# Rescheduling at phase boundaries in a raw-semaphore transformer block: output stores, first gated-projection turn, bias row, residual and first convolution order, and extra PE matmuls

A Trainium2 kernel in raw Bass, reviewed for correctness before it was run.

## The reference

~~~python
import math
import jax, jax.numpy as jnp
from jax import lax
import numpy as np
D_MODEL = 2048
BATCH = 1
SEQ = 256
DEPTH = 1
CHUNK = 64
EPS = 1e-6
GMLP_BLOCK = 128
GMLP_WIDTH = D_MODEL // 2
GMLP_GROUPS = 8
GMLP_GROUP_DIM = GMLP_WIDTH // GMLP_GROUPS
HEAD_DIM = 64
N_Q_HEADS = 16
N_KV_HEADS = 4
GQA_GROUP = N_Q_HEADS // N_KV_HEADS
WINDOW = 128
WINDOW_CHUNKS = WINDOW // CHUNK
Q_WIDTH = N_Q_HEADS * HEAD_DIM
KV_WIDTH = N_KV_HEADS * HEAD_DIM
N_BUCKETS = 32
MAX_DISTANCE = 128
D_FF = 4 * D_MODEL
CONV_WIDTH = 3
OFF_U = 0
OFF_V = OFF_U + GMLP_WIDTH
OFF_Q = OFF_V + GMLP_WIDTH
OFF_K = OFF_Q + Q_WIDTH
OFF_KV = OFF_K + KV_WIDTH
OFF_GA = OFF_KV + KV_WIDTH
OFF_GB = OFF_GA + D_MODEL
IN_COLS = OFF_GB + D_MODEL
kernel_name = "hybrid_gmlp_swa_sink_block"
def rms_norm(x, g):
    xf = x.astype(jnp.float32)
    y = xf * lax.rsqrt(jnp.mean(xf * xf, axis=-1, keepdims=True) + EPS)
    return (y * g.astype(jnp.float32)).astype(x.dtype)
def layer_norm(x, g, b):
    xf = x.astype(jnp.float32)
    mu = jnp.mean(xf, axis=-1, keepdims=True)
    var = jnp.mean(jnp.square(xf - mu), axis=-1, keepdims=True)
    y = (xf - mu) * lax.rsqrt(var + EPS)
    return (y * g.astype(jnp.float32) + b.astype(jnp.float32)).astype(x.dtype)
def t5_bucket(rel):
    nb = N_BUCKETS // 2
    ret = (rel > 0).astype(jnp.int32) * nb
    n = jnp.abs(rel)
    max_exact = nb // 2
    nf = jnp.maximum(n, 1).astype(jnp.float32)
    large = max_exact + (jnp.log(nf / max_exact) / math.log(MAX_DISTANCE / max_exact)
                         * (nb - max_exact)).astype(jnp.int32)
    large = jnp.minimum(large, nb - 1)
    return ret + jnp.where(n < max_exact, n, large)
def gmlp_branch(u, v, ln_v_g, ln_v_b, w_spatial, b_spatial):
    b, s, _ = v.shape
    v = layer_norm(v, ln_v_g, ln_v_b)
    vb = v.reshape(b, s // GMLP_BLOCK, GMLP_BLOCK, GMLP_GROUPS, GMLP_GROUP_DIM)
    pos = jnp.arange(GMLP_BLOCK)
    mask = (pos[None, :] // CHUNK) <= (pos[:, None] // CHUNK)
    ws = jnp.where(mask[None], w_spatial, jnp.zeros((), w_spatial.dtype))
    sp = jnp.einsum('gij,bnjgc->bnigc', ws, vb) + b_spatial.T[None, None, :, :, None]
    return u * sp.reshape(b, s, GMLP_WIDTH)
def swa_branch(q, k, v, rel_bias, sinks):
    b, s, _ = q.shape
    nc = s // CHUNK
    kw = WINDOW_CHUNKS * CHUNK
    qc = q.reshape(b, nc, CHUNK, N_KV_HEADS, GQA_GROUP, HEAD_DIM)
    pad = (WINDOW_CHUNKS - 1) * CHUNK
    def band(t):
        tp = jnp.pad(t, ((0, 0), (pad, 0), (0, 0)))
        tp = tp.reshape(b, nc + WINDOW_CHUNKS - 1, CHUNK, N_KV_HEADS, HEAD_DIM)
        parts = [tp[:, w:w + nc] for w in range(WINDOW_CHUNKS)]
        return jnp.concatenate(parts, axis=2)
    kb, vb = band(k), band(v)
    scores = jnp.einsum('bcqhgd,bckhd->bchgqk', qc, kb).astype(jnp.float32) / math.sqrt(HEAD_DIM)
    qi = jnp.arange(CHUNK)[:, None]
    kj = jnp.arange(kw)[None, :]
    rel = kj - pad - qi
    bias = rel_bias.astype(jnp.float32)[t5_bucket(rel)]
    bias = jnp.transpose(bias, (2, 0, 1)).reshape(N_KV_HEADS, GQA_GROUP, CHUNK, kw)
    scores = scores + bias[None, None]
    key_pos = jnp.arange(nc)[:, None] * CHUNK + jnp.arange(kw)[None, :] - pad
    valid = (key_pos >= 0)[None, :, None, None, None, :]
    scores = jnp.where(valid, scores, jnp.float32(-1e30))
    sink = sinks.astype(jnp.float32).reshape(N_KV_HEADS, GQA_GROUP)[None, None, :, :, None, None]
    m = jnp.maximum(jnp.max(scores, axis=-1, keepdims=True), sink)
    p = jnp.exp(scores - m)
    probs = p / (jnp.sum(p, axis=-1, keepdims=True) + jnp.exp(sink - m))
    out = jnp.einsum('bchgqk,bckhd->bcqhgd', probs.astype(v.dtype), vb)
    return out.reshape(b, s, Q_WIDTH)
def conv_ffn(h, w_up, conv_w, w_down):
    s = h.shape[1]
    up = h @ w_up
    upp = jnp.pad(up, ((0, 0), (CONV_WIDTH - 1, 0), (0, 0)))
    conv = sum(upp[:, i:i + s] * conv_w[i] for i in range(CONV_WIDTH))
    gate, val = conv[..., :D_FF], conv[..., D_FF:]
    return (jax.nn.gelu(gate, approximate=True) * val) @ w_down
def setup_inputs(seed: int = 0) -> dict:
    key = jax.random.key(seed)
    ks = jax.random.split(key, 20)
    f32 = jnp.float32
    nrm = lambda k, shp, sc: jax.random.normal(k, shp, f32) * sc
    return {
        "x": nrm(ks[0], (BATCH, SEQ, D_MODEL), 1.0),
        "ln_pre_mix": 1.0 + nrm(ks[1], (D_MODEL,), 0.05),
        "w_in": nrm(ks[2], (D_MODEL, IN_COLS), D_MODEL ** -0.5),
        "ln_v_g": 1.0 + nrm(ks[3], (GMLP_WIDTH,), 0.05),
        "ln_v_b": nrm(ks[4], (GMLP_WIDTH,), 0.02),
        "w_spatial": nrm(ks[5], (GMLP_GROUPS, GMLP_BLOCK, GMLP_BLOCK), GMLP_BLOCK ** -0.5),
        "b_spatial": 1.0 + nrm(ks[6], (GMLP_GROUPS, GMLP_BLOCK), 0.1),
        "rel_bias": nrm(ks[7], (N_BUCKETS, N_Q_HEADS), 0.2),
        "sinks": nrm(ks[8], (N_Q_HEADS,), 0.5),
        "w_a_out": nrm(ks[9], (GMLP_WIDTH, D_MODEL), GMLP_WIDTH ** -0.5),
        "w_b_out": nrm(ks[10], (Q_WIDTH, D_MODEL), Q_WIDTH ** -0.5),
        "w_o": nrm(ks[11], (D_MODEL, D_MODEL), D_MODEL ** -0.5),
        "ln_post_mix": 1.0 + nrm(ks[12], (D_MODEL,), 0.05),
        "ln_pre_ffn": 1.0 + nrm(ks[13], (D_MODEL,), 0.05),
        "w_up": nrm(ks[14], (D_MODEL, 2 * D_FF), D_MODEL ** -0.5),
        "conv_w": nrm(ks[15], (CONV_WIDTH, 2 * D_FF), CONV_WIDTH ** -0.5),
        "w_down": nrm(ks[16], (D_FF, D_MODEL), D_FF ** -0.5),
        "ln_post_ffn": 1.0 + nrm(ks[17], (D_MODEL,), 0.05),
    }
def reference(x, ln_pre_mix, w_in, ln_v_g, ln_v_b, w_spatial, b_spatial, rel_bias, sinks,
              w_a_out, w_b_out, w_o, ln_post_mix, ln_pre_ffn, w_up, conv_w, w_down,
              ln_post_ffn):
    for _ in range(DEPTH):
        h = rms_norm(x, ln_pre_mix)
        proj = h @ w_in
        z = jax.nn.gelu(proj[..., OFF_U:OFF_Q], approximate=True)
        u, v_sg = z[..., :GMLP_WIDTH], z[..., GMLP_WIDTH:]
        q = proj[..., OFF_Q:OFF_K]
        k = proj[..., OFF_K:OFF_KV]
        v = proj[..., OFF_KV:OFF_GA]
        gate_a = jax.nn.sigmoid(proj[..., OFF_GA:OFF_GB])
        gate_b = jax.nn.sigmoid(proj[..., OFF_GB:])
        y_a = gmlp_branch(u, v_sg, ln_v_g, ln_v_b, w_spatial, b_spatial) @ w_a_out
        y_b = swa_branch(q, k, v, rel_bias, sinks) @ w_b_out
        mix = (gate_a * y_a + gate_b * y_b) @ w_o
        x = x + rms_norm(mix, ln_post_mix)
        h2 = rms_norm(x, ln_pre_ffn)
        x = x + rms_norm(conv_ffn(h2, w_up, conv_w, w_down), ln_post_ffn)
    return x
_drawn_inputs = setup_inputs
def setup_inputs(seed=0):
    import zlib
    import numpy as np
    out = dict(_drawn_inputs(seed))
    spreads = {}
    factors = {'ln_v_b': 5.617, 'sinks': 8.0}
    for name, (base, spread) in spreads.items():
        noise = np.random.default_rng([zlib.crc32(name.encode()), seed]).standard_normal(out[name].shape)
        drawn = base * np.exp(spread * noise) if base else spread * noise
        out[name] = __import__('jax').numpy.asarray(drawn.astype(out[name].dtype))
    for name, factor in factors.items():
        out[name] = (out[name] * factor).astype(out[name].dtype)
    return out
~~~

## The kernel before

This version passed the check below.

Parts that the change does not touch are left out, as marked.

~~~python
import math
from contextlib import ExitStack
import concourse.bass as bass
from concourse import mybir
ALU = mybir.AluOpType
ACT = mybir.ActivationFunctionType
AX = mybir.AxisListType
F32 = mybir.dt.float32
F32R = mybir.dt.float32r
P = 128
S = 256
T = S // P
D = 2048
KD = D // P
GW = 1024
G8 = GW // P
CHUNK = 64
HD = 64
HQ = 16
HKV = 4
REP = HQ // HKV
QW = HQ * HD
KVW = HKV * HD
BUCKETS = 32
FF = 4 * D
EPS = 1e-6
OFF_V = GW
OFF_Q = 2 * GW
OFF_GA = OFF_Q + QW + 2 * KVW
REL = 192
UNIT = 2048
HALF = UNIT // 2
RAW = 4
RING = 4
GC = 256
SW = 1024
N_QKV = 0
N_VSG = N_QKV + 2 * 2 * (QW + 2 * KVW) // GC
N_U = N_VSG + KD
N_GATE = N_U + 2 * 2 * GW // GC
N_Y = N_GATE + 2 * 2 * 2 * D // GC
N_WO = N_Y + 2 * 2 * D // GC
N_UP = N_WO + 2 * KD
N_DOWN = N_UP + 2 * 2 * 2 * FF // GC
N_END = N_DOWN + 2 * FF // P
G_QKV = 0
G_U = G_QKV + (QW + 2 * KVW) // GC
G_GATE = G_U + GW // GC
G_Y = G_GATE + 2 * D // GC
G_UP = G_Y + 2 * D // GC
G_END = G_UP + 2 * FF // GC
def block_program(nc, x, ln_pre_mix, w_in, ln_v_g, ln_v_b, w_spatial, b_spatial, rel_bias, sinks, w_a_out, w_b_out,
# ... lines 53 to 55 left out
    bias_rows = nc.dram_tensor("bias_rows", (CHUNK, HQ * REL), F32, kind="Internal").ap()
# ... lines 57 to 59 left out
    with ExitStack() as ctx:
        def sb(name, shape, dt=F32):
            return ctx.enter_context(nc.sbuf_tensor(name, shape, dt))
        def sem(name):
            return ctx.enter_context(nc.semaphore(name))
# ... lines 65 to 132 left out
        ps = ctx.enter_context(nc.psum_tensor("ps", [P, 8, 512], F32))
# ... lines 134 to 196 left out
        MIX_IN, LNV, MIX_OUT, FFN_IN, FFN_OUT = 0, 2, 4, 6, 8
        SWEEP_MIX, SWEEP_FFN = 10, 14
        ZSUM, ZNEG = 18, 20
        WARM, WARM_OUT = 28, 29
        ROOT, RECIP = 32, 64
        MAX, TOP, SHIFT, SINKEXP, SUM, DEN, RDEN = range(7)
        ATT = (10, 9)
        SHIFTED = (6, 5)
        XC = 512
        CONV = 6
        YS = 3
# ... lines 208 to 213 left out
        def _(sp):
            def load(m, slot, src):
                if not (isinstance(m, int) and m == 0):
                    sp.wait_ge(lo_ready, 8 * m + (2 * slot - 6))
                dst = raw[:, slot, :].rearrange("p (k c) -> p k c", k=src.shape[1])
                sp.dma_start(dst, src).then_inc(raw_landed[slot], 16)
            for t in range(T):
                sp.dma_start(xn[:, t, :], x[t * P:(t + 1) * P, :]).then_inc(x_landed[t], 16)
            def units_a(m, w, c0, c1):
                for s in range(RAW):
                    load(m, s, w[:, s % 2 * 8:s % 2 * 8 + 8, bass.ds((c0, c1)[s // 2], GC)])
            def units_b(m, w, i, c0):
                for s in range(RAW):
                    load(m, s, w[:, bass.ds(8 * i + 2 * s, 2), c0:c0 + SW])
# ... lines 228 to 232 left out
            for base, turns, off in ((N_U // 8, GW // (2 * GC), 0), (N_GATE // 8, 2 * D // (2 * GC), OFF_GA)):
                with sp.Fori(0, turns) as i:
                    units_a(i + base, w_in, i * (2 * GC) + off, i * (2 * GC) + (off + GC))
            with sp.Fori(0, D // (2 * GC)) as i:
                for s in range(RAW):
                    load(i + N_Y // 8, s, (w_a_out, w_b_out)[s % 2][:, :, bass.ds(i * (2 * GC) + s // 2 * GC, GC)])
            for sweep in range(2):
                for i in range(KD // 8):
                    units_b(N_WO // 8 + sweep * (KD // 8) + i, w_o, i, sweep * SW)
            with sp.Fori(0, FF // GC) as i:
                units_a(i + N_UP // 8, w_up, i * GC, i * GC + FF)
            for sweep in range(2):
                with sp.Fori(0, FF // P // 8) as i:
                    units_b(i + (N_DOWN // 8 + sweep * (FF // P // 8)), w_down, i, sweep * SW)
            for t in range(T):
                for c in range(2):
                    sp.wait_ge(fin, 2 * t + c + 1)
                    sp.dma_start(out[t * P:(t + 1) * P, c * SW:(c + 1) * SW], x1[:, t, c * SW:(c + 1) * SW])\
                      .then_inc(out_stored, 16)
            sp.wait_ge(out_stored, 16 * 2 * T)
        @block.gpsimd
        def _(pool):
            pool.memset(stat[:, WARM:WARM + 1], 1.0).then_inc(warm_set, 1)
            pool.memset(ident[:], 0.0).then_inc(pool_done, 1)
            pool.wait_ge(pool_done, 1)
            pool.affine_select(out=ident[:], in_=ident[:], compare_op=ALU.not_equal, fill=1.0, base=0,
                               pattern=[[-1, P]], channel_multiplier=1).then_inc(ident_ready, 1)
            pool.memset(kT[:, :, 0:CHUNK], 0.0).then_inc(pool_done, 1)
            pool.memset(vT[:, :, 0:CHUNK], 0.0).then_inc(pool_done, 1)
# ... lines 262 to 267 left out
        def _(act):
            def split(m, h, fresh=False):
                act.wait_ge(raw_landed[h // 2], 16 * m + 16)
                if not fresh:
                    act.wait_ge(half_used, 8 * m + (h - RING + 1))
                act.activation(w_hi[:, h % RING, :], raw[:, h // 2, h % 2 * HALF:(h % 2 + 1) * HALF], ACT.Copy)\
                   .then_inc(hi_ready, 1)
            def split_xs(m, h, src):
                act.wait_ge(half_used, 8 * m + (h - RING + 1))
                act.activation(xs[:, h % RING, 0, :], src, ACT.Copy)
                split(m, h)
            def copy_out(g, bank, used):
                act.wait_ge(half_used, used)
                if not (isinstance(g, int) and g == 0):
                    act.wait_ge(summed, g)
                act.activation(lo_part, ps[:, bank:bank + 2, S:2 * S], ACT.Copy).then_inc(copied, 1)
            def split_rows(which, before, quarter):
                for k in range(4 * quarter, 4 * quarter + 4):
                    act.wait_ge(tr_done, before + k + 1)
# ... lines 287 to 294 left out
            def load_root_table(i):
                act.activation(stat[:, WARM_OUT + i:WARM_OUT + i + 1], stat[:, WARM:WARM + 1], ACT.Sqrt)
            act.dma_start(gnat[0:KD, 0, :], ln_pre_mix.rearrange("(k p) -> k p", p=P)).then_inc(small["gmix"], 16)
            act.dma_start(gnat[0:KD, 1, :], ln_pre_ffn.rearrange("(k p) -> k p", p=P)).then_inc(small["gffn"], 16)
            act.dma_start(relb[:], rel_bias).then_inc(small["relb"], 16)
            act.dma_start(onehot[:], bucket_onehot).then_inc(small["onehot"], 16)
# ... lines 301 to 320 left out
            for m in range(N_VSG // 8):
# ... lines 322 to 327 left out
                if m == 1:
                    act.wait_ge(bias_out, 1)
                    act.dma_start(bias_rows.rearrange("q (h r) -> h q r", h=HQ),
                                  biasrow[0:HQ].unsqueeze(1).broadcast_to([HQ, CHUNK, REL])).then_inc(bias_stored, 16)
                if m == 2:
                    act.wait_ge(bias_stored, 16)
# ... lines 334 to 350 left out
            act.activation(sink[:].rearrange("p (k a b) -> p k a b", a=2, b=2),
                           sink_nat[:].rearrange("p (k b a) -> p k a b", a=2, b=2), ACT.Copy).then_inc(sink_ready, 1)
            for h in range(8):
                split(m + 1, h)
            m = N_U // 8
            for h in range(4):
                split(m, h)
            act.wait_ge(half_used, N_U)
            for t in range(T):
                act.activation(zv[:, t, :], ps[:, 4 + 2 * t:6 + 2 * t, :], ACT.Gelu_apprx_tanh,
# ... lines 361 to 371 left out
            for h in range(8):
# ... lines 373 to 375 left out
                if h == 7:
                    copy_out(G_U + 2, 0, N_U + 12)
            def gate_turn(kv, n, first=False):
                j = 2 * kv + n
                m = j + N_GATE // 8
# ... lines 381 to 391 left out
                act.activation(z_st, zv[:, :, bass.ds(j * P, P)], ACT.Copy)
                act.activation(w_st, wsT[:, j, :], ACT.Copy).then_inc(staged, 1)
                split(m, 3)
                copy_out(2 * j + (G_GATE - 1), 2, 8 * m)
                if first:
                    act.wait_ge(summed, G_GATE)
                    act.activation(uT, uT, ACT.Gelu_apprx_tanh).then_inc(u_gelu, 1)
                split(m, 4)
                split(m, 5)
# ... lines 401 to 404 left out
                split(m, 7)
                copy_out(2 * j + G_GATE, 0, 8 * m + 4)
                act.wait_ge(p_tr, j + 1)
                act.activation(pT, ps[:, 5, :].rearrange("p (g q) -> p g q", g=REP), ACT.Copy).then_inc(p_cp, 1)
            gate_turn(0, 0, first=True)
            gate_turn(0, 1)
            with act.Fori(1, HKV) as kv:
                for n in range(2):
                    gate_turn(kv, n)
            def y_turn(i, first=False):
                m = i + N_Y // 8
                g = 4 * i + G_Y
                for h in range(8):
                    if first and h == 3:
                        act.wait_ge(half_used, N_Y)
                        act.wait_ge(sp_step, 2 * G8)
                        for q in range(2):
                            act.activation(actT[:, 4 * q:4 * q + 4, 0, :], uT[:, 4 * q:4 * q + 4, :], ACT.Copy)\
                               .then_inc(br_hi, 1)
                        act.wait_ge(pv_out, 2 * HKV)
                        for q in range(2):
                            act.activation(actT[:, G8 + 4 * q:G8 + 4 * q + 4, 0, :], qT[:, 4 * q:4 * q + 4, :],
                                           ACT.Copy).then_inc(br_hi, 1)
                    split(m, h)
                    if h == 1 and not first:
                        copy_out(g - 2, 0, 8 * m - 2)
                    if h == 3:
                        copy_out(g - 1, 2, 8 * m)
                        for off in (0, KD):
                            part = gates[:, bass.ds(4 * i + off, 4), :]
                            act.activation(part, part, ACT.Sigmoid).then_inc(sig_done, 1)
                    if h == 5:
                        copy_out(g, 0, 8 * m + 2)
                    if h == 7:
                        copy_out(g + 1, 2, 8 * m + 4)
            y_turn(0, first=True)
            with act.Fori(1, (N_WO - N_Y) // 8) as i:
                y_turn(i)
            act.wait_ge(br_lo, 4)
            for t in range(T):
                act.dma_start(x2[:, t, :], x[t * P:(t + 1) * P, :]).then_inc(x2_landed[t], 16)
            act.dma_start(gain, ln_post_mix.partition_broadcast(P)).then_inc(small["gain"], 16)
            for sweep in range(2):
                for i in range(2):
                    m = N_WO // 8 + 2 * sweep + i
                    for h in range(8):
# ... lines 451 to 457 left out
                        if sweep == 1 and i == 0 and h == 3:
                            act.wait_ge(half_used, 8 * m)
                            for t in range(T):
                                square(ps[:, 4 + 2 * t:6 + 2 * t, :], junk_mix[:, t, :], SWEEP_MIX + t)
# ... lines 462 to 465 left out
            for t in range(T):
                if t == 0:
                    act.wait_ge(tile0_done, 1)
                else:
                    act.wait_ge(half_used, N_UP)
                square(ps[:, 2 * t:2 * t + 2, :], junk_mix[:, T + t, :], SWEEP_MIX + T + t)
                root(MIX_OUT, t, 2 * T)
# ... lines 473 to 476 left out
            def gelu_of(it):
                act.wait_ge(conv_step, 2 * CONV * it + CONV)
                if not (isinstance(it, int) and it == 0):
                    act.wait_ge(ff_done, it)
                act.activation(gelu, cgate, ACT.Gelu_apprx_tanh).then_inc(gelu_done, 1)
            def up_turn(it, first=False):
                m = it + N_UP // 8
                for h in range(4 if first else 0, 8):
# ... lines 485 to 499 left out
            with act.Fori(2, FF // GC) as it:
                up_turn(it)
            def down_turn(sweep, i, first=False):
                m = i + (N_DOWN // 8 + sweep * (FF // P // 8))
                if sweep == 0:
                    act.wait_ge(ff_done, 4 * i + 4)
                for h in range(8):
# ... lines 507 to 510 left out
                    if first and sweep == 1 and h == 3:
                        act.wait_ge(half_used, N_DOWN + FF // P)
                        for t in range(T):
                            square(ps[:, 4 + 2 * t:6 + 2 * t, :], actT[:, 2 * t:2 * t + 2, :, :], SWEEP_FFN + t)
# ... lines 515 to 523 left out
            for t in range(T):
                if t == 0:
                    act.wait_ge(tile0_done, 2)
                else:
                    act.wait_ge(half_used, N_END)
                square(ps[:, 2 * t:2 * t + 2, :], actT[:, 4 + 2 * t:6 + 2 * t, :, :], SWEEP_FFN + T + t)
                root(FFN_OUT, t, 4 * T)
        @block.vector
        def _(dve):
# ... lines 533 to 536 left out
            def split_xs(m, h, src):
                dve.wait_ge(hi_ready, 8 * m + (h + 1))
                dve.tensor_tensor(xs[:, h % RING, 1, :], src, xs[:, h % RING, 0, :].bitcast(F32), ALU.subtract)
                split(m, h)
            def add_out(g, bank, dst):
                dve.wait_ge(copied, g + 1)
                dve.tensor_tensor(dst, ps[:, bank:bank + 2, 0:S], lo_part, ALU.add).then_inc(summed, 1)
            def mean_square(col, width, t, sem, count):
                dve.wait_ge(sem, count)
                c = stat[:, col + t:col + t + 1]
                dve.tensor_scalar(c, c, 1.0 / width, EPS, ALU.mult, ALU.add).then_inc(ms_done, 1)
            def recip(col, t, before):
# ... lines 549 to 551 left out
                dve.wait_ge(rs_done, before + t + 1)
            def split_rows(which, before, quarter):
                for k in range(4 * quarter, 4 * quarter + 4):
                    dve.wait_ge(hi_split, before + k + 1)
# ... lines 556 to 561 left out
                                  stat[:, sweep_col + T + t:sweep_col + T + t + 1], ALU.add).then_inc(tot_done, 1)
            for t in range(T):
                mean_square(MIX_IN, D, t, sq_done, t + 1)
                recip(MIX_IN, t, 0)
                dve.tensor_scalar(xn[:, t, :], xn[:, t, :], stat[:, RECIP + MIX_IN + t:RECIP + MIX_IN + t + 1], None,
                                  ALU.mult).then_inc(xr_done, 1)
            dve.wait_ge(setup_tr, 1)
            dve.tensor_copy(gvec[:], ps[:, 0, 0:2 * KD].rearrange("p (a k) -> p a k", a=2)).then_inc(setup_cp, 1)
            for quarter in range(4):
                split_rows(0, 0, quarter)
                split(0, quarter)
            dve.wait_ge(small["relb"], 16)
            dve.tensor_copy(relperm[0:BUCKETS].rearrange("p (k a b) -> p k a b", a=2, b=2),
                            relb[:].rearrange("p (k b a) -> p k a b", a=2, b=2)).then_inc(rb_perm, 1)
            dve.wait_ge(pool_done, 4)
            outs = [qT[:, 2 * g:2 * g + 2, :] for g in range(QW // GC)] + [ksum, vT[:, :, CHUNK:]]
            for m in range(N_VSG // 8):
                for h in range(RING if m == 0 else 0, 8):
                    split(m, h)
                    if h == 3:
                        add_out(2 * m - 1, 2, outs[2 * m - 1])
                    if h == 7:
                        add_out(2 * m, 0, outs[2 * m])
                if m == 0:
                    dve.wait_ge(bias_mm, 1)
                    dve.tensor_copy(biasrow[0:HQ], ps[0:HQ, 4, 0:REL]).then_inc(bias_out, 1)
            m = N_VSG // 8
            for h in range(8):
                split(m, h)
                if h == 3:
                    add_out(G_U - 1, 2, outs[G_U - 1])
            for h in range(8):
                split(m + 1, h)
                if h == 3:
                    for c in range(2):
# ... lines 597 to 636 left out
            def pv_copy(kv, n):
                dve.wait_ge(pv_mm, 2 * kv + (n + 1))
                dve.tensor_copy(qT[:, bass.ds(2 * kv, 2), n * P:(n + 1) * P],
                                ps[:, 6, 0:2 * P].rearrange("d (a q) -> d a q", a=2)).then_inc(pv_out, 1)
            def gate_turn(kv, n, first=False):
                j = 2 * kv + n
                m = j + N_GATE // 8
# ... lines 644 to 692 left out
                dve.tensor_tensor(spat, ps[:, 7, 0:S].rearrange("c (t i) -> c t i", t=T),
                                  bsp[:, j, :].unsqueeze(1).broadcast_to([P, T, P]), ALU.add).then_inc(sp_step, 1)
                dve.wait_ge(sp_step, 2 * j + 1)
                dve.tensor_tensor(uT[:, j, :].rearrange("c (t i) -> c t i", t=T),
                                  uT[:, j, :].rearrange("c (t i) -> c t i", t=T), spat, ALU.mult).then_inc(sp_step, 1)
            gate_turn(0, 0, first=True)
            gate_turn(0, 1)
            with dve.Fori(1, HKV) as kv:
                for n in range(2):
                    gate_turn(kv, n)
            def branch(g, bank, c, which):
                done = YS * c
                if which == 0:
                    add_out(g, bank, ysum)
                    dve.wait_ge(summed, g + 1)
                    dve.tensor_tensor(yprod, ysum, gates[:, bass.ds(2 * c, 2), :], ALU.mult).then_inc(y_step, 1)
                else:
                    dve.wait_ge(y_step, done + 1)
                    add_out(g, bank, ysum)
                    dve.wait_ge(summed, g + 1)
                    dve.tensor_tensor(ysum, ysum, gates[:, bass.ds(2 * c + KD, 2), :], ALU.mult).then_inc(y_step, 1)
                    dve.wait_ge(y_step, done + 2)
                    dve.tensor_tensor(gates[:, bass.ds(2 * c, 2), :], ysum, yprod, ALU.add).then_inc(y_step, 1)
            def y_turn(i, first=False):
                m = i + N_Y // 8
                g = 4 * i + G_Y
                for h in range(8):
                    if first and h == 3:
                        for q in range(4):
                            dve.wait_ge(br_hi, q + 1)
                            src = uT[:, 4 * q:4 * q + 4, :] if q < 2 else qT[:, 4 * q - G8:4 * q - G8 + 4, :]
                            dve.tensor_tensor(actT[:, 4 * q:4 * q + 4, 1, :], src,
                                              actT[:, 4 * q:4 * q + 4, 0, :].bitcast(F32), ALU.subtract)\
                               .then_inc(br_lo, 1)
                    split(m, h)
                    if h == 1 and not first:
                        dve.wait_ge(y_step, 6 * i - 3)
                        branch(g - 2, 0, 2 * i - 1, 0)
                    if h == 2 and first:
                        pv_copy(HKV - 1, 1)
                    if h == 3 and not first:
                        branch(g - 1, 2, 2 * i - 1, 1)
                    if h == 3 and first:
                        add_out(g - 1, 2, gates[:, 2 * KD - 2:2 * KD, :])
                    if h == 5:
                        dve.wait_ge(sig_done, 2 * i + 2)
                        if not first:
                            dve.wait_ge(y_step, 6 * i)
                        branch(g, 0, 2 * i, 0)
                    if h == 7:
                        branch(g + 1, 2, 2 * i, 1)
            y_turn(0, first=True)
            with dve.Fori(1, (N_WO - N_Y) // 8) as i:
                y_turn(i)
            def two(v):
                return v.rearrange("p (b c) -> p b c", b=2)
            def sweep_out(bank, t, dst, gains, sq_before):
                dve.wait_ge(sq_done, sq_before + t + 1)
                dve.tensor_tensor(two(dst), ps[:, bank + 2 * t:bank + 2 * t + 2, :], two(gains), ALU.mult)\
                   .then_inc(sw_out, 1)
            for sweep in range(2):
# ... lines 754 to 767 left out
            for h in range(3):
                split(m, h)
            def residual(piece):
                for t in range(T):
                    part = x1[:, t, piece * XC:(piece + 1) * XC]
                    if piece == 0:
                        recip(MIX_OUT, t, 2 * T)
                        dve.wait_ge(x2_landed[t], 16)
                    if piece == 0 or piece * XC == SW:
                        dve.wait_ge(sw_out, (T if piece else 0) + t + 1)
                    dve.scalar_tensor_tensor(out=part, in0=part,
                                             scalar=stat[:, RECIP + MIX_OUT + t:RECIP + MIX_OUT + t + 1],
                                             in1=x2[:, t, piece * XC:(piece + 1) * XC],
                                             op0=ALU.mult, op1=ALU.add).then_inc(x1_done, 1)
            for t in range(T):
                total(MIX_OUT, SWEEP_MIX, t, 2 * T)
                mean_square(MIX_OUT, D, t, tot_done, t + 1)
                if t == 0:
                    sweep_out(0, t, x1[:, t, SW:D], gain[:, SW:D], 3 * T)
            residual(0)
            split_rows(1, KD, 0)
            residual(1)
            split_rows(1, KD, 1)
            sweep_out(0, 1, x1[:, 1, SW:D], gain[:, SW:D], 3 * T)
            residual(2)
            split_rows(1, KD, 2)
            split(m, 3)
            residual(3)
            split_rows(1, KD, 3)
            for half in (gsum, vsum):
                ins = dve.memset(half[:, :, 0:2], 0.0)
            ins.then_inc(halo, 1)
            dve.wait_ge(halo, 1)
            def conv(g, local, it, src, dst, tile0):
                done = CONV * local
                dve.wait_ge(summed, g + 1)
# ... lines 804 to 811 left out
                    for a in range(2):
                        dve.wait_ge(conv_step, done + (2 * (1 - i) + a + 1))
                        dve.scalar_tensor_tensor(out=dst[:, a, :], in0=src[:, a, i:i + S], scalar=w(i, a),
                                                 in1=dst[:, a, :], op0=ALU.mult, op1=ALU.add).then_inc(conv_step, 1)
            def gate_half(it, first=False):
                g = 2 * it + G_UP
                if not first:
                    dve.wait_ge(conv_step, 2 * CONV * it)
                add_out(g, 0, gsum[:, :, 2:])
                if first:
                    dve.wait_ge(rrow_tr, 1)
                    dve.tensor_copy(rrow[:], ps[:, 4, 0:S]).then_inc(rrow_done, 1)
                    dve.wait_ge(rrow_done, 1)
                if not first:
                    dve.wait_ge(gelu_done, it)
                conv(g, 2 * it, it, gsum, cgate, 0)
            def value_half(it, first=False):
                g = 2 * it + (G_UP + 1)
                dve.wait_ge(conv_step, 2 * CONV * it + CONV)
                add_out(g, 2, vsum[:, :, 2:])
                if not first:
                    dve.wait_ge(ff_done, it)
                conv(g, 2 * it + 1, it, vsum, cval, FF // P)
            def product(it):
                dve.wait_ge(gelu_done, it + 1)
                dve.wait_ge(conv_step, 2 * CONV * it + 2 * CONV)
                dve.tensor_tensor(ffT[:, bass.ds(2 * it, 2), :], gelu, cval, ALU.mult).then_inc(ff_done, 1)
            def up_turn(it, first=False, second=False):
                m = it + N_UP // 8
                for h in range(4 if first else 0, 8):
                    split(m, h)
                    if first and h == 6:
                        for t in range(T):
                            mean_square(FFN_IN, D, t, sq_done, 4 * T + t + 1)
                    if first and h == 7:
                        for t in range(T):
                            recip(FFN_IN, t, 3 * T)
                            col = RECIP + FFN_IN + t
                            dve.tensor_copy(rrep[:, t, :], stat[:, col:col + 1].broadcast_to([P, P])).then_inc(rrep_done, 1)
                    if h == 3:
                        value_half(it - 1, first=second)
                    if h == 7:
                        gate_half(it, first=first)
                        if not first:
                            product(it - 1)
            up_turn(0, first=True)
            up_turn(1, second=True)
            with dve.Fori(2, FF // GC) as it:
                up_turn(it)
            def down_turn(sweep, i, first=False):
                m = i + (N_DOWN // 8 + sweep * (FF // P // 8))
                for h in range(8):
# ... lines 864 to 867 left out
                    if first and sweep == 1 and h == 3:
                        dve.wait_ge(small["gain2"], 16)
                        for t in range(T):
                            sweep_out(4, t, yn[0][:, t, :], gain2[:, 0:SW], 5 * T)
            down_turn(0, 0, first=True)
            with dve.Fori(1, FF // P // 8) as i:
                down_turn(0, i)
            down_turn(1, 0, first=True)
            with dve.Fori(1, FF // P // 8) as i:
                down_turn(1, i)
            def result(t, sweep):
                dve.wait_ge(sw_out, (2 + sweep) * T + t + 1)
                part = x1[:, t, sweep * SW:(sweep + 1) * SW]
                dve.scalar_tensor_tensor(out=part, in0=yn[sweep][:, t, :],
                                         scalar=stat[:, RECIP + FFN_OUT + t:RECIP + FFN_OUT + t + 1], in1=part,
                                         op0=ALU.mult, op1=ALU.add).then_inc(fin, 1)
            for t in range(T):
                total(FFN_OUT, SWEEP_FFN, t, 5 * T)
                mean_square(FFN_OUT, D, t, tot_done, T + t + 1)
                if t == 0:
                    sweep_out(0, t, yn[1][:, t, :], gain2[:, SW:D], 6 * T)
            recip(FFN_OUT, 0, 4 * T)
            result(0, 0)
            result(0, 1)
            recip(FFN_OUT, 1, 4 * T)
            result(1, 0)
            sweep_out(0, 1, yn[1][:, 1, :], gain2[:, SW:D], 6 * T)
            result(1, 1)
        @block.tensor
        def _(pe):
            def half_a(m, h, k0, k_first, k_last, bank):
                pe.wait_ge(lo_ready, 8 * m + (h + 1))
                slot = h % RING
                for k in range(k0, k0 + 4):
                    for c in range(GC // P):
                        at = (k - k0) * GC + c * P
                        pe.matmul(ps[:, bank + c, :], w_hi[:, slot, at:at + P],
                                  actT[:, k, :, :].rearrange("p a s -> p (a s)"), start=(k == k_first), stop=False)
                        ins = pe.matmul(ps[:, bank + c, 0:S], w_lo[:, slot, at:at + P], actT[:, k, 0, :],
                                        start=False, stop=(k == k_last))
                ins.then_inc(half_used, 1)
            def half_b(m, h, bank, first, last, x_hi, x_lo, signal_tile0=False):
                pe.wait_ge(lo_ready, 8 * m + (h + 1))
                slot = h % RING
                for t in range(T):
# ... lines 913 to 919 left out
                    if signal_tile0 and t == 0:
                        ins.then_inc(tile0_done, 1)
                ins.then_inc(half_used, 1)
            def bank_free(g):
                if not (isinstance(g, int) and g < 2):
# ... lines 925 to 934 left out
            def rows(src, before, ready, counts, banks_read=None):
                def ahead(h):
                    for k in range((0, 8, 12, 16)[h], (8, 12, 16, 16)[h]):
                        if k >= 4:
                            pe.wait_ge(lo_split, before + k - 3)
                        for t in range(T):
                            if k % 4 == 0:
                                pe.wait_ge(ready, counts(k // 4, t))
                            ins = pe.transpose(ps[:, 4 + k % 4, t * P:(t + 1) * P], src[:, t, k * P:(k + 1) * P], ident[:])
                        ins.then_inc(tr_done, 1)
                    if h == 0 and banks_read is not None:
                        pe.wait_ge(*banks_read)
                    pe.wait_ge(lo_split, before + 4 * h + 4)
                return ahead
            pe.wait_ge(ident_ready, 1)
            pe.wait_ge(small["gmix"], 16)
            pe.wait_ge(small["gffn"], 16)
            for a in range(2):
                ins = pe.transpose(ps[:, 0, a * KD:(a + 1) * KD], gnat[0:KD, a, :], ident[0:KD, 0:KD])
            ins.then_inc(setup_tr, 1)
            group_turn(0, 0, rows=rows(xn, 0, xr_done, lambda quarter, t: t + 1))
            pe.wait_ge(rb_perm, 1)
            pe.wait_ge(small["onehot"], 16)
            pe.matmul(ps[0:HQ, 4, 0:REL], relperm[0:BUCKETS], onehot[:], start=True, stop=True).then_inc(bias_mm, 1)
            with pe.Fori(1, N_VSG // 8) as m:
                group_turn(m, 2 * m)
            pe.wait_ge(bias_out, 1)
            for k in range(KD):
                if k == 8:
                    pe.wait_ge(summed, G_U)
                    for c in range(2):
                        for q in range(S // CHUNK):
                            ins = pe.transpose(ps[:, c, q * P:(q + 1) * P], vT[:, c, q * CHUNK:q * CHUNK + P], ident[:])
                        ins.then_inc(v_tr, 1)
                    pe.wait_ge(small["convw"], 16)
# ... lines 970 to 983 left out
            with pe.Fori(0, (N_GATE - N_U) // 8) as i:
                group_turn(i + N_U // 8, 2 * i + G_U)
            def gate_turn(kv, n, first=False):
                j = 2 * kv + n
                def scores():
                    if not first:
                        pe.wait_ge(sp_step, 2 * j)
                    pe.wait_ge(staged, j + 1)
                    for t in range(T):
# ... lines 993 to 1008 left out
                def values():
                    pe.wait_ge(p_cp, j + 1)
                    if not first:
                        pe.wait_ge(pv_out, j)
                    for g in range(2):
                        for par in range(2):
# ... lines 1015 to 1021 left out
            with pe.Fori(1, HKV) as kv:
                for n in range(2):
                    gate_turn(kv, n)
            def y_turn(i, first=False):
                for h in range(8):
                    q = h // 2
# ... lines 1028 to 1034 left out
            with pe.Fori(1, (N_WO - N_Y) // 8) as i:
                y_turn(i)
            def b_turn(m, bank, halves, first=False, last=False):
                for h in halves:
                    half_b(m, h, bank, first and h == 0, last and h == 7, xs[:, h % RING, 0, :], xs[:, h % RING, 1, :],
                           signal_tile0=(last and bank == 0 and h == 7))
            for sweep in range(2):
                bank = 4 - 4 * sweep
                m = N_WO // 8 + 2 * sweep
                if sweep == 1:
                    pe.wait_ge(summed, G_UP)
                b_turn(m, bank, range(8), first=True)
                b_turn(m + 1, bank, range(8), last=True)
            def spread_rrow():
                for t in range(T):
                    pe.wait_ge(rrep_done, t + 1)
                    ins = pe.transpose(ps[:, 4, t * P:(t + 1) * P], rrep[:, t, :], ident[:])
                ins.then_inc(rrow_tr, 1)
            group_turn(N_UP // 8, G_UP, {3: lambda: pe.wait_ge(sw_out, 2 * T),
                                         7: spread_rrow},
                       rows(x1, KD, x1_done, lambda quarter, t: T * quarter + t + 1, (sw_out, T + 1)))
            with pe.Fori(1, FF // GC) as it:
                group_turn(it + N_UP // 8, 2 * it + G_UP)
            turns = FF // P // 8
            for sweep in range(2):
                bank = 4 - 4 * sweep
                m = N_DOWN // 8 + sweep * turns
                if sweep == 1:
                    pe.wait_ge(summed, G_END)
                b_turn(m, bank, range(8), first=True)
                with pe.Fori(1, turns - 1) as i:
                    b_turn(i + m, bank, range(8))
                b_turn(m + turns - 1, bank, range(8), last=True)
_INS = ["x", "ln_pre_mix", "w_in", "ln_v_g", "ln_v_b", "w_spatial", "b_spatial", "rel_bias", "sinks", "w_a_out",
        "w_b_out", "w_o", "ln_post_mix", "ln_pre_ffn", "w_up", "conv_w", "w_down", "ln_post_ffn"]
_OUTS = [((1, S, D), "float32")]
# ... lines 1071 to 1079 left out
def kernel(**inputs):
# ... lines 1081 to 1086 left out
    for name in _INS + ["bucket_onehot"]:
        a = bucket_onehot() if name == "bucket_onehot" else _np.ascontiguousarray(inputs[name])
        arrays[f"in_{name}_dram"] = a
        args.append(nc.dram_tensor(f"in_{name}_dram", a.shape, _mybir.dt.from_np(a.dtype), kind="ExternalInput").ap())
    for i, (shape, dtype) in enumerate(_OUTS):
        dt = _mybir.dt.from_np(_np.dtype(dtype))
        args.append(nc.dram_tensor(f"out_{i}_dram", shape, dt, kind="ExternalOutput").ap())
# ... lines 1094 to 1098 left out
~~~

## The change

The change shortens the stalls where one phase of the block hands over to the next, leaving the arithmetic untouched. Branch activations are split into `actT` quarter by quarter as the last gate group releases each quarter, and the first projection group is drained earlier. The bias row copy, the second residual piece and the first gate convolution move to places where DVE has less to wait for. The last output tile is stored in smaller pieces, and identity matmuls keep the PE clock up across two gaps.

~~~diff
--- before.py
+++ after.py
@@ -243,14 +243,13 @@
                 units_a(i + N_UP // 8, w_up, i * GC, i * GC + FF)
             for sweep in range(2):
                 with sp.Fori(0, FF // P // 8) as i:
                     units_b(i + (N_DOWN // 8 + sweep * (FF // P // 8)), w_down, i, sweep * SW)
-            for t in range(T):
-                for c in range(2):
-                    sp.wait_ge(fin, 2 * t + c + 1)
-                    sp.dma_start(out[t * P:(t + 1) * P, c * SW:(c + 1) * SW], x1[:, t, c * SW:(c + 1) * SW])\
-                      .then_inc(out_stored, 16)
-            sp.wait_ge(out_stored, 16 * 2 * T)
+            pieces = [(0, 0, SW), (0, SW, D), (1, 0, SW), (1, SW, SW + SW // 2), (1, SW + SW // 2, D)]
+            for i, (t, c0, c1) in enumerate(pieces):
+                sp.wait_ge(fin, i + 1)
+                sp.dma_start(out[t * P:(t + 1) * P, c0:c1], x1[:, t, c0:c1]).then_inc(out_stored, 16)
+            sp.wait_ge(out_stored, 16 * len(pieces))
         @block.gpsimd
         def _(pool):
             pool.memset(stat[:, WARM:WARM + 1], 1.0).then_inc(warm_set, 1)
             pool.memset(ident[:], 0.0).then_inc(pool_done, 1)
@@ -414,27 +413,31 @@
             def y_turn(i, first=False):
                 m = i + N_Y // 8
                 g = 4 * i + G_Y
                 for h in range(8):
-                    if first and h == 3:
-                        act.wait_ge(half_used, N_Y)
-                        act.wait_ge(sp_step, 2 * G8)
+                    if first and h in (1, 3):
+                        branch_out = (uT, qT)[h // 2]
+                        if h == 1:
+                            act.wait_ge(sp_step, 2 * G8)
+                        else:
+                            act.wait_ge(pv_out, 2 * HKV)
                         for q in range(2):
-                            act.activation(actT[:, 4 * q:4 * q + 4, 0, :], uT[:, 4 * q:4 * q + 4, :], ACT.Copy)\
-                               .then_inc(br_hi, 1)
-                        act.wait_ge(pv_out, 2 * HKV)
-                        for q in range(2):
-                            act.activation(actT[:, G8 + 4 * q:G8 + 4 * q + 4, 0, :], qT[:, 4 * q:4 * q + 4, :],
+                            quarter = h // 2 * 2 + q
+                            act.wait_ge(half_used, N_Y - 3 + quarter)
+                            act.activation(actT[:, 4 * quarter:4 * quarter + 4, 0, :], branch_out[:, 4 * q:4 * q + 4, :],
                                            ACT.Copy).then_inc(br_hi, 1)
                     split(m, h)
                     if h == 1 and not first:
                         copy_out(g - 2, 0, 8 * m - 2)
-                    if h == 3:
+                    if h == (2 if first else 3):
                         copy_out(g - 1, 2, 8 * m)
+                    if h == 3 and first:
+                        copy_out(g, 0, 8 * m + 2)
+                    if h == (4 if first else 3):
                         for off in (0, KD):
                             part = gates[:, bass.ds(4 * i + off, 4), :]
                             act.activation(part, part, ACT.Sigmoid).then_inc(sig_done, 1)
-                    if h == 5:
+                    if h == 5 and not first:
                         copy_out(g, 0, 8 * m + 2)
                     if h == 7:
                         copy_out(g + 1, 2, 8 * m + 4)
             y_turn(0, first=True)
@@ -567,10 +570,10 @@
                                   ALU.mult).then_inc(xr_done, 1)
             dve.wait_ge(setup_tr, 1)
             dve.tensor_copy(gvec[:], ps[:, 0, 0:2 * KD].rearrange("p (a k) -> p a k", a=2)).then_inc(setup_cp, 1)
             for quarter in range(4):
+                split(0, quarter)
                 split_rows(0, 0, quarter)
-                split(0, quarter)
             dve.wait_ge(small["relb"], 16)
             dve.tensor_copy(relperm[0:BUCKETS].rearrange("p (k a b) -> p k a b", a=2, b=2),
                             relb[:].rearrange("p (k b a) -> p k a b", a=2, b=2)).then_inc(rb_perm, 1)
             dve.wait_ge(pool_done, 4)
@@ -579,13 +582,13 @@
                 for h in range(RING if m == 0 else 0, 8):
                     split(m, h)
                     if h == 3:
                         add_out(2 * m - 1, 2, outs[2 * m - 1])
+                    if m == 1 and h == 3:
+                        dve.wait_ge(bias_mm, 1)
+                        dve.tensor_copy(biasrow[0:HQ], ps[0:HQ, 4, 0:REL]).then_inc(bias_out, 1)
                     if h == 7:
                         add_out(2 * m, 0, outs[2 * m])
-                if m == 0:
-                    dve.wait_ge(bias_mm, 1)
-                    dve.tensor_copy(biasrow[0:HQ], ps[0:HQ, 4, 0:REL]).then_inc(bias_out, 1)
             m = N_VSG // 8
             for h in range(8):
                 split(m, h)
                 if h == 3:
@@ -699,12 +702,13 @@
             gate_turn(0, 1)
             with dve.Fori(1, HKV) as kv:
                 for n in range(2):
                     gate_turn(kv, n)
-            def branch(g, bank, c, which):
+            def branch(g, bank, c, which, is_out=False):
                 done = YS * c
                 if which == 0:
-                    add_out(g, bank, ysum)
+                    if not is_out:
+                        add_out(g, bank, ysum)
                     dve.wait_ge(summed, g + 1)
                     dve.tensor_tensor(yprod, ysum, gates[:, bass.ds(2 * c, 2), :], ALU.mult).then_inc(y_step, 1)
                 else:
                     dve.wait_ge(y_step, done + 1)
@@ -716,10 +720,10 @@
             def y_turn(i, first=False):
                 m = i + N_Y // 8
                 g = 4 * i + G_Y
                 for h in range(8):
-                    if first and h == 3:
-                        for q in range(4):
+                    if first and h in (1, 3):
+                        for q in (h - 1, h):
                             dve.wait_ge(br_hi, q + 1)
                             src = uT[:, 4 * q:4 * q + 4, :] if q < 2 else qT[:, 4 * q - G8:4 * q - G8 + 4, :]
                             dve.tensor_tensor(actT[:, 4 * q:4 * q + 4, 1, :], src,
                                               actT[:, 4 * q:4 * q + 4, 0, :].bitcast(F32), ALU.subtract)\
@@ -729,17 +733,18 @@
                         dve.wait_ge(y_step, 6 * i - 3)
                         branch(g - 2, 0, 2 * i - 1, 0)
                     if h == 2 and first:
                         pv_copy(HKV - 1, 1)
+                        add_out(g - 1, 2, gates[:, 2 * KD - 2:2 * KD, :])
                     if h == 3 and not first:
                         branch(g - 1, 2, 2 * i - 1, 1)
                     if h == 3 and first:
-                        add_out(g - 1, 2, gates[:, 2 * KD - 2:2 * KD, :])
+                        add_out(g, 0, ysum)
                     if h == 5:
                         dve.wait_ge(sig_done, 2 * i + 2)
                         if not first:
                             dve.wait_ge(y_step, 6 * i)
-                        branch(g, 0, 2 * i, 0)
+                        branch(g, 0, 2 * i, 0, is_out=first)
                     if h == 7:
                         branch(g + 1, 2, 2 * i, 1)
             y_turn(0, first=True)
             with dve.Fori(1, (N_WO - N_Y) // 8) as i:
@@ -784,10 +789,10 @@
                 mean_square(MIX_OUT, D, t, tot_done, t + 1)
                 if t == 0:
                     sweep_out(0, t, x1[:, t, SW:D], gain[:, SW:D], 3 * T)
             residual(0)
+            residual(1)
             split_rows(1, KD, 0)
-            residual(1)
             split_rows(1, KD, 1)
             sweep_out(0, 1, x1[:, 1, SW:D], gain[:, SW:D], 3 * T)
             residual(2)
             split_rows(1, KD, 2)
@@ -817,15 +822,16 @@
                 g = 2 * it + G_UP
                 if not first:
                     dve.wait_ge(conv_step, 2 * CONV * it)
                 add_out(g, 0, gsum[:, :, 2:])
-                if first:
-                    dve.wait_ge(rrow_tr, 1)
-                    dve.tensor_copy(rrow[:], ps[:, 4, 0:S]).then_inc(rrow_done, 1)
-                    dve.wait_ge(rrow_done, 1)
                 if not first:
                     dve.wait_ge(gelu_done, it)
-                conv(g, 2 * it, it, gsum, cgate, 0)
+                    conv(g, 2 * it, it, gsum, cgate, 0)
+            def first_gate_conv():
+                dve.wait_ge(rrow_tr, 1)
+                dve.tensor_copy(rrow[:], ps[:, 4, 0:S]).then_inc(rrow_done, 1)
+                dve.wait_ge(rrow_done, 1)
+                conv(G_UP, 0, 0, gsum, cgate, 0)
             def value_half(it, first=False):
                 g = 2 * it + (G_UP + 1)
                 dve.wait_ge(conv_step, 2 * CONV * it + CONV)
                 add_out(g, 2, vsum[:, :, 2:])
@@ -847,8 +853,10 @@
                         for t in range(T):
                             recip(FFN_IN, t, 3 * T)
                             col = RECIP + FFN_IN + t
                             dve.tensor_copy(rrep[:, t, :], stat[:, col:col + 1].broadcast_to([P, P])).then_inc(rrep_done, 1)
+                    if second and h == 1:
+                        first_gate_conv()
                     if h == 3:
                         value_half(it - 1, first=second)
                     if h == 7:
                         gate_half(it, first=first)
@@ -874,12 +882,12 @@
                 down_turn(0, i)
             down_turn(1, 0, first=True)
             with dve.Fori(1, FF // P // 8) as i:
                 down_turn(1, i)
-            def result(t, sweep):
+            def result(t, sweep, c0=0, c1=SW):
                 dve.wait_ge(sw_out, (2 + sweep) * T + t + 1)
-                part = x1[:, t, sweep * SW:(sweep + 1) * SW]
-                dve.scalar_tensor_tensor(out=part, in0=yn[sweep][:, t, :],
+                part = x1[:, t, sweep * SW + c0:sweep * SW + c1]
+                dve.scalar_tensor_tensor(out=part, in0=yn[sweep][:, t, c0:c1],
                                          scalar=stat[:, RECIP + FFN_OUT + t:RECIP + FFN_OUT + t + 1], in1=part,
                                          op0=ALU.mult, op1=ALU.add).then_inc(fin, 1)
             for t in range(T):
                 total(FFN_OUT, SWEEP_FFN, t, 5 * T)
@@ -891,9 +899,10 @@
             result(0, 1)
             recip(FFN_OUT, 1, 4 * T)
             result(1, 0)
             sweep_out(0, 1, yn[1][:, 1, :], gain2[:, SW:D], 6 * T)
-            result(1, 1)
+            result(1, 1, 0, SW // 2)
+            result(1, 1, SW // 2, SW)
         @block.tensor
         def _(pe):
             def half_a(m, h, k0, k_first, k_last, bank):
                 pe.wait_ge(lo_ready, 8 * m + (h + 1))
@@ -945,14 +954,18 @@
                     if h == 0 and banks_read is not None:
                         pe.wait_ge(*banks_read)
                     pe.wait_ge(lo_split, before + 4 * h + 4)
                 return ahead
+            def keep_clock(count):
+                for _ in range(count):
+                    pe.matmul(ps[:, 7, 0:P], ident[:], ident[:], start=True, stop=True)
             pe.wait_ge(ident_ready, 1)
             pe.wait_ge(small["gmix"], 16)
             pe.wait_ge(small["gffn"], 16)
             for a in range(2):
                 ins = pe.transpose(ps[:, 0, a * KD:(a + 1) * KD], gnat[0:KD, a, :], ident[0:KD, 0:KD])
             ins.then_inc(setup_tr, 1)
+            keep_clock(8)
             group_turn(0, 0, rows=rows(xn, 0, xr_done, lambda quarter, t: t + 1))
             pe.wait_ge(rb_perm, 1)
             pe.wait_ge(small["onehot"], 16)
             pe.matmul(ps[0:HQ, 4, 0:REL], relperm[0:BUCKETS], onehot[:], start=True, stop=True).then_inc(bias_mm, 1)
@@ -1049,10 +1062,11 @@
                 for t in range(T):
                     pe.wait_ge(rrep_done, t + 1)
                     ins = pe.transpose(ps[:, 4, t * P:(t + 1) * P], rrep[:, t, :], ident[:])
                 ins.then_inc(rrow_tr, 1)
+            keep_clock(15)
             group_turn(N_UP // 8, G_UP, {3: lambda: pe.wait_ge(sw_out, 2 * T),
-                                         7: spread_rrow},
+                                         6: spread_rrow},
                        rows(x1, KD, x1_done, lambda quarter, t: T * quarter + t + 1, (sw_out, T + 1)))
             with pe.Fori(1, FF // GC) as it:
                 group_turn(it + N_UP // 8, 2 * it + G_UP)
             turns = FF // P // 8
~~~

## The check

The check is the build for the chip, then a run in the instruction-level simulator with its race detector on. The run must end, and the outputs must be finite and agree with the reference within bounds. The ways it can end:

A. it passes
B. a data race: two accesses to the same memory (SBUF, PSUM or DRAM) that nothing orders, a PSUM bank conflict among them
C. a semaphore race: a wait that different increments can meet, or an increment or clear that is not ordered with a wait and can change what the wait sees
D. deadlock or hang: instructions wait on each other for ever, whether the build finds the cycle, the simulator stops, or the run times out
E. NaN or inf turns up in an output or on the way
F. wrong values: finite, but they differ from the reference by more than the check allows
G. a read of memory that was never written or still holds another tile's data, or an access out of bounds
H. the build refuses the kernel: no space, an operand or instruction that the hardware rules do not allow, or a check of the builder such as low-precision accumulation
I. the chip stops the program with an error

## The review, before the run

The places are taken in order of risk. Some called bodies are not shown, so a few points rest on the visible neighbours.

**First gate convolution, moved to turn 1 at `h == 1`.** This place deserves the least trust. `gelu_of(0)` on ACT waits `conv_step` 6. DVE now produces that only after `split(m, 1)` of turn 1, which needs ACT's own `split(m, 1)`. If ACT called `gelu_of(it - 1)` before that split, the two engines would lock.
- The call is in lines not shown. ACT's odd-`h` pattern, with its bank 2 copy-out at `h == 3`, puts the call at or after `h == 1`, after the split.
- `add_out(G_UP, ...)` stays in turn 0, so `copy_out(G_UP + 1)` still finds `summed` at G_UP+1.
- The `conv_step` order is kept: gate gives 1–6, then `value_half(0)` gives 7–12. `gate_half(1)` waits 12 before overwriting `gsum`.

**`spread_rrow`, hook 7 to 6.** PE waits `rrep_done`, which DVE produces in turn 0 after `split(m, 7)`. ACT's `split(m, 7)` needs only `half_used` 8m+4, so PE stopping around half 6 blocks nobody. Bank 4 was released by the `lo_split` wait ahead of half 3.

**`keep_clock`, bank 7, no wait of its own.**
- The first call (8 matmuls) follows `ident_ready`, and nothing has read bank 7 yet.
- The second call (15) follows the second `w_o` sweep. Banks 6–7 still held sweep 0, tile 1, read by ACT's `square` and DVE's `sweep_out`. `sweep_out` waits `sq_done`. By analogy with the visible down-projection code, it sits at `h == 3` of the first unit of sweep 1.
- PE's last `half_b` waits `lo_ready` from DVE splits issued a dozen halves later, so both reads are finished. `split_xs` already relies on the same in-order completion: its subtraction carries no increment.
- Later transposes into bank 7 come from PE itself. Operands are [128,128], and each matmul is start and stop.

**`actT` quarters in the first y turn.** N_Y = 120, and the last gate turn is m = 14. Its halves 4–7 read k-quarters 0–3 and raise `half_used` to 117–120. `N_Y - 3 + quarter` gives 117, 118, 119, 120, an exact match. `uT` is covered by `sp_step` 16 and `qT` by `pv_out` 8. DVE's low parts wait `br_hi` q+1, with `(h - 1, h)` giving 0,1 and 2,3.

**First y turn, possible cycle.**
- ACT order: high quarters 0,1; splits 1,2; `copy_out(g-1)`; quarters 2,3; split 3; `copy_out(g)`.
- DVE order: low 0,1; splits 1,2; `pv_copy`; `add_out(g-1)`; low 2,3; split 3; `add_out(g)`.
- `copy_out(g)` needs `half_used` 122. PE reaches it from splits 0–1 and low quarters that DVE produces before waiting on that copy. This holds even if PE asks for all four `br_lo`.
- `lo_part` is protected by `summed` g, and bank 2 by PE's `bank_free`.
- `ysum` is written at `h == 3` and read at `h == 5` behind `summed` g+1. `is_out=first` prevents a second add. Sigmoid precedes `sig_done` 2.

**Bias row.** The copy runs once, at m = 1, `h == 3`. ACT waits `bias_out` after its m = 1 half loop, and PE waits before reusing bank 4. QKV groups use banks 0–3.

**Early `split(0, quarter)`.** The first four transposes need no `lo_split`. ACT can therefore reach its first split in either natural order, and DVE then frees the banks.

**`residual(1)` earlier.** `x1_done` still counts pieces in order. Piece 1 reads the sweep 0 half already awaited by piece 0.

**Stores.** There are five `result` increments and five waits, 1 to 5. Column ranges match (1024–1536, 1536–2048 for the last). The final wait is 80.

**Numerics and initialisation.** No formula, dtype or operand changes, and the halo memset is still awaited.

Chances: A 0.86, B 0.04, C 0.01, D 0.05, E 0.005, F 0.02, G 0.005, H 0.005, I 0.005.

Forecast: A

## The result

The version passed the check.

## Which parts matter

Each of these was run through the same check:

- the change without its part at lines 247 to 433 (from `for t in range(T):`) of the kernel before: deadlocked ("DeadlockException: Deadlock detected! / simulate(): machine quiescent with 9 timeline(s) still parked — deadlock: /   core 0 I-1057: parked on SemWait { wait: SyncWait { sync_type: semaphore, id: 128, ant_name: Some("summed"), wait_mode: sem_ge_imm, wait_value: Some(27), wait_reg: None }, receive_overhead_ns: 8 }")
- the change without its part at lines 436 to 587 (from `if h == 5:`) of the kernel before: failed with a data race ("RaceCondition: Single-core race (core 0) / WRITE(arena) without proper synchronization with prior op WRITE(arena) which is Activation instruction #269, but this WRITE is only synchronized with Activation instructions through #265. / Prior Instruction I-1048 : ACT Activation wait:S[summed]>=26 out=[dt.float32@arena_set+24128:[[24640, 128], [1, 512]]] in=[dt.float32@ps_set+256:[[4096, 128], [512, 2], [1, 256]], 0, 1, 0] func=ActivationFunctionType.Copy  update:S[copied]++1")

## Why

The version passed, so the waits and counts held in that run. Two runs with a part left out show that, in the first `y_turn`, ACT's early copy of group 26 and the guard at `h == 5` need each other.

**Group 26 in the first `y_turn`.** The constants give G_Y = 26 and N_Y = 120, with m = 15 and g = 26. One `lo_part` serves all groups, handed over by `copied` and `summed`. ACT's `copy_out` waits `act.wait_ge(summed, g)`, and DVE's `add_out` waits `dve.wait_ge(copied, g + 1)`. Each group must therefore be copied once and added once. On ACT, the added `h == 3 and first` copy is paired with `if h == 5 and not first`. On DVE, `add_out(g, 0, ysum)` is paired with `is_out=first`.

**Left out, lines 247 to 433.**
- ACT loses the `h == 3` copy of group 26 but keeps the guard at `h == 5`, so group 26 is never copied.
- In code order, DVE reaches `add_out(26)` at `h == 3` of the first turn and waits for `copied` 27.
- ACT goes on to `copy_out(27)` at `h == 7` and waits for `summed` 27, which only that `add_out` raises.
- The message shows a wait on `summed` for 27. It names no engine. Another waiter on the same value, such as PE's partly hidden `bank_free`, is possible, but the missing copy is the same cause.
- That part also restores ACT's old places for the quarters, `copy_out(25)` and the sigmoids, and the old four stores. The run stopped long before the stores, so it says nothing about them.

**Left out, lines 436 to 587.**
- The old `if h == 5:` returns, so group 26 is copied at `h == 3` and again at `h == 5`.
- The second copy's waits (`half_used` 122, `summed` 26) were already met before the first copy. Nothing orders its write of `lo_part` after the first.
- The prior write in the report waits `summed` >= 26 and reads `ps` at offset 256, which is bank 0: `copy_out(26)`, #269.
- Counting back gives split 3 as #268, quarters 3 and 2 as #267 and #266, and `copy_out(25)` as #265. `summed` 26 follows from `copy_out(25)`, which agrees with "only synchronized with Activation instructions through #265". The later write is not named in the report.
- The same part restores the old place of the bias copy and the old split order. The run reported no fault there before the first `y_turn`, so nothing shows that these two moves are needed for correctness.

**Places the pass alone supports.**
- `actT` quarters: the last gate turn is m = 14, and its halves 4 to 7 raise `half_used` to 117 to 120. `N_Y - 3 + quarter` matches. One less, and this wait alone would no longer keep ACT from overwriting a quarter PE still reads (not run).
- `ysum` is written at `h == 3` and read at `h == 5` behind `dve.wait_ge(summed, g + 1)`, with no writer between.
- Stores: five `result` calls raise `fin` to 5, and five pieces wait 1 to 5 over the same column ranges. With the old four stores, the last would wait only for 4 while its second half was still to be written (not run).
- `first_gate_conv` comes after DVE's `split(m, 1)` in turn 1. ACT's call of `gelu_of(0)` is in lines left out. Placed before ACT's `split(m, 1)` of that turn, it would form a cycle (not run). The pass rules that out here.
- `keep_clock(15)` writes bank 7 with no wait of its own. The `lo_ready` waits of the preceding `w_o` sweep stand behind it. The DVE code between them is partly left out.

The evidence does not settle whether any move saves time.

## On a chip

The pass says nothing about whether `keep_clock(8)` and `keep_clock(15)` keep the PE clock up. The Trainium skill's TensorE page ties the faster clock to about 3.4 µs of sustained activity in a free-running window, so that needs a timed run on a chip. The same skill's ScalarE page gives loose table budgets (65536 ULP for sqrt, 400 for exp), and nothing shown compares those tables with the values used here.

## The review in hindsight

The forecast was right. The step that the two partial runs bear on was the cycle trace of the first y turn, which listed both engines in order and found that "`copy_out(g)` needs `half_used` 122", reached from work DVE does before it waits on that copy. It also noted that "`is_out=first` prevents a second add". The two partial runs fail in exactly this area.

One gap is real. The review closed the double-use question on the DVE side only. It did not state that ACT copies group 26 exactly once, through `if h == 5 and not first`. Both partial runs turn on that line: with the guard but no early copy there is a deadlock, and with the early copy but no guard there is a race on `lo_part`.

The review put the least trust in the moved gate convolution and closed it by inference about lines not shown. That caution was fair, and the pass agrees with the inference.

One sentence understates its case: "the first four transposes need no `lo_split`" is true, but so do the next four, since the first four k blocks are two transposes each.

## What to carry to other kernels

When a hand-over through one shared buffer is moved for a single special trip, count producer and consumer calls for that trip on both engines. In the two partial runs a missing copy deadlocked, and a second copy of the same group was a data race on the shared buffer. A wait whose value was already met before an earlier call does not order a repeated write after that call's write, and issue order on one engine did not satisfy the race detector here.
